# A change to a kernel

A Trainium2 kernel in raw Bass. Each change is traced through the code before it is run; then its result is given, and at the end why.

## The inputs

From the reference program:

~~~python
D_MODEL = 1024
BATCH = 1
SEQ = 512
DEPTH = 2
N_MIXERS = 2
EPS = 1e-6
NEG_INF = -1e30
HG_HEADS = 8
HG_DK = 128
HG_DV = D_MODEL // HG_HEADS
HG_CHUNK = 64
NSA_HEADS = 16
NSA_KV = 4
NSA_GROUP = NSA_HEADS // NSA_KV
NSA_HD = D_MODEL // NSA_HEADS
CMP_LEN = 32
CMP_STRIDE = 16
SEL_LEN = 64
SEL_TOPK = 16
WINDOW = 512
Q_BLOCK = 32
FORCED_SCORE = 1e4
D_FF = 2816
CONV_W = 3
DEPTH_2 = 1
D_MIX = D_MODEL
ATT_WIDTH = D_MIX // 2
POOL_WIDTH = D_MIX - ATT_WIDTH
HEAD_DIM = 64
N_HEADS = ATT_WIDTH // HEAD_DIM
IDX_HEADS = 4
IDX_DIM = 64
IDX_ROPE_DIM = 32
INDEX_TOPK = 256
POOL_WINDOWS = (2, 4, 8, 16)
N_POOL_GROUPS = len(POOL_WINDOWS)
POOL_CH = POOL_WIDTH // N_POOL_GROUPS
ROPE_THETA = 10000.0
NORM_EPS = 1e-6
Q_BLOCK_2 = 128
IN_SPLITS = (ATT_WIDTH, ATT_WIDTH, ATT_WIDTH, IDX_HEADS * IDX_DIM, IDX_DIM, IDX_HEADS, POOL_WIDTH)
IN_COLS = sum(IN_SPLITS)
_drawn_inputs = setup_inputs
def setup_inputs(seed=0):
    out = dict(first_inputs(seed))
    for name, value in second_inputs(seed + 1).items():
        if name != "x":
            out[name + "_2"] = value
    return out
def setup_inputs(seed=0):
    import zlib
    import numpy as np
    out = dict(_drawn_inputs(seed))
    spreads = {}
    factors = {'norm_mix': 4.153,
     'norm_ffn': 4.608,
     'hg_gnorm': 6.855,
     'nsa_cmp_pe': 4.018,
     'ffn_conv_b': 6.146,
     'ffn1_norm_2': 4.722,
     'mix_norm_2': 4.058,
     'q_norm_2': 8.0,
     'k_norm_2': 8.0,
     'ffn2_norm_2': 7.487,
     'pool_scale_2': 2.713}
    for name, (base, spread) in spreads.items():
        noise = np.random.default_rng([zlib.crc32(name.encode()), seed]).standard_normal(out[name].shape)
        drawn = base * np.exp(spread * noise) if base else spread * noise
        out[name] = __import__('jax').numpy.asarray(drawn.astype(out[name].dtype))
    for name, factor in factors.items():
        out[name] = (out[name] * factor).astype(out[name].dtype)
    return out
~~~

## The kernel

This version passes the check below. Parts that the changes do not touch are left out, as marked.

~~~python
import numpy as np
import concourse.bass as bass
import concourse.mybir as mybir
F32 = mybir.dt.float32
F32R = mybir.dt.float32r
I32 = mybir.dt.int32
ALU = mybir.AluOpType
ACT = mybir.ActivationFunctionType
AX = mybir.AxisListType
P = 128
S = 512
D = 1024
KD = D // P
TT = S // P
FF = 2816
KF = FF // P
EPS = 1e-6
# ... lines 18 to 24 stand in the diff
class Engine:
    def __init__(self, prog, name, raw):
        self.prog, self.name, self.e = prog, name, raw
        self.sem = prog.nc.alloc_semaphore("done_" + name)
        self.n = 0
        self.seen = {}
    def did(self, instruction, name=None):
        instruction.then_inc(self.sem, 1)
        self.n += 1
        if name is not None:
            self.prog.events[name] = Event(self, self.n, self.prog.loop)
        return instruction
    def wait(self, *names):
        for name in names:
            self.prog.wait(self, name)
    def reach(self, sem, const, step=0):
        loop = self.prog.loop
        if loop is None or step == 0:
            if const > 0:
                self.e.wait_ge(sem, const)
        else:
            assert const > 0, const
            self.e.wait_ge(sem, loop["i"] * step + const)
            self.settle()
    def settle(self, always=False):
        if (always or self.name in ("scalar", "gpsimd")) and self.prog.loop is not None:
            self.e.sem_inc(self.prog.settled[self.name], 1)
class Program:
    def __init__(self, nc, per_loop):
        self.nc = nc
        self.per_loop = per_loop
        self.learned = {}
        self.events = {}
        self.loop = None
        self.v = Engine(self, "vector", nc.vector)
        self.a = Engine(self, "scalar", nc.scalar)
        self.g = Engine(self, "gpsimd", nc.gpsimd)
        self.p = Engine(self, "tensor", nc.tensor)
        self.s = Engine(self, "sync", nc.sync)
        self.settled = {n: nc.alloc_semaphore("settled_" + n) for n in ("scalar", "gpsimd", "vector", "tensor")}
        self.engines = [self.v, self.a, self.g, self.p, self.s]
    def wait(self, eng, name):
        loop = self.loop
        ev = self.events.get(name)
        here = ev is not None and loop is not None and ev.loop is loop
        if not here:
            if ev is not None:
                const = ev.const
                if ev.loop is not None:
                    L = ev.loop
                    const += (L["count"] - 1) * L["per"][ev.eng.name]
                key = (ev.eng.name, None)
                if eng.seen.get(key, 0) < const:
                    eng.e.wait_ge(ev.eng.sem, const)
                    eng.seen[key] = const
            if loop is not None and name in loop["last"]:
                producer, k = loop["last"][name]
                src = next(x for x in self.engines if x.name == producer)
                self.wait_iter(eng, src, loop["base"][producer] + k - loop["per"][producer])
            return
        self.wait_iter(eng, ev.eng, ev.const)
    def wait_iter(self, eng, src, const):
        loop = self.loop
        key = (src.name, loop["name"])
        if eng.seen.get(key, -10**9) >= const:
            return
        eng.seen[key] = const
        per = loop["per"][src.name]
        if per:
            assert const > 0, (loop["name"], const)
            eng.e.wait_ge(src.sem, loop["i"] * per + const)
            eng.settle()
        elif const > 0:
            eng.e.wait_ge(src.sem, const)
    def run_loop(self, name, count, body):
        base = {e.name: e.n for e in self.engines}
        per, last = self.per_loop.get(name, ({e.name: 0 for e in self.engines}, {}))
        with self.nc.Fori(0, count) as i:
            L = dict(name=name, i=i, count=count, base=base, per=per, last=last)
            self.loop = L
# ... lines 105 to 150 left out
class Kernel:
    def __init__(self, nc, io, const_at, per_loop):
# ... lines 153 to 166 left out
        width = const_at['ones'][0] + P
        self.const = sb("const", [P, width])
# ... lines 169 to 230 left out
            ins = self.nc.tensor.matmul(out, lhsT, rhs, start=start, stop=stop)
            if at == len(items) - 1:
                ins.then_inc(self.s_mm, 1)
            if each_sum and stop:
                if at == len(items) - 1:
                    each_sum(n, lambda e: self.group_done(e, k, step))
                else:
                    self.p.did(ins, f"sum{n}")
                    each_sum(n, lambda e, n=n: e.wait(f"sum{n}"))
                n += 1
    def group_done(self, eng, k, step=0):
        eng.reach(self.s_mm, self.U + k + 1 + SPL, step)
    def mod_unit(self, layer, part, kt, acc, k, step=0):
        m = self.M + k
        raw = self.m_raw[m % 2]
        if m >= 2:
            self.g.reach(self.s_mac, m - 1, step)
        cols = bass.ds(part * D, D) if not isinstance(part, int) else slice(part * D, (part + 1) * D)
        self.nc.gpsimd.dma_start(raw[:, :], self.io["ada_w"][layer, kt * P:(kt + 1) * P, cols]) \
            .then_inc(self.s_m[m % 2], 16)
        self.v.reach(self.s_m[m % 2], 16 * (m // 2 + 1), 8 * step)
        if m >= 1:
            self.v.reach(self.s_mac, m, step)
        if kt == 0:
            ins = self.nc.vector.tensor_scalar(acc, raw[:, :], self.cvec[:, kt:kt + 1], None, ALU.mult)
        else:
            ins = self.nc.vector.scalar_tensor_tensor(acc, raw[:, :], self.cvec[:, kt:kt + 1], acc,
                                                      ALU.mult, ALU.add)
        ins.then_inc(self.s_mac, 1)
    def mod_sums(self, slots, bank):
        self.p.reach(self.s_mac, self.M)
        self.p.wait(f"bank{bank}")
        for j, slot in enumerate(slots):
            for n in range(KD):
                ins = self.nc.tensor.matmul(self.ps[:, bank, j * KD + n:j * KD + n + 1],
                                            self.m_acc[:, slot, n * P:(n + 1) * P],
                                            self.c("ones")[:, 0:1], start=True, stop=True)
        self.p.did(ins, "mod_sum")
    def mod_add(self, layer, parts, bank):
        self.v.wait("mod_sum")
        for j, part in enumerate(parts):
            self.v.did(self.nc.vector.tensor_tensor(self.mod[:, layer, part, :], self.ps[:, bank, j * KD:(j + 1) * KD],
                                                    self.mod_b[:, layer, part, :], ALU.add), f"bank{bank}")
            self.pr.events[f"mod{layer}{part}"] = self.pr.events[f"bank{bank}"]
    def mod_finish(self, layer, part, slot, bank):
        self.mod_sums([slot], bank)
        self.mod_add(layer, [part], bank)
    def group_load(self, k, step, pieces):
        for u in range(4):
            def halves(raw, u=u):
                two = raw[:, :].rearrange("p (kk c) -> p kk c", kk=2)
                for (kk, cols), src in pieces(u):
                    yield two[:, kk, cols], src
            self.load_unit(halves, k + u, step)
    @staticmethod
    def k_tiles(w, u, cols):
        for kk in range(2):
            kt = 2 * u + kk
            width = cols.stop - cols.start if isinstance(cols, slice) else 512
            yield (kk, slice(0, width)), w[kt * P:(kt + 1) * P, cols]
    def feature_products(self, u, banks):
        def products(hi, lo):
            for kk in range(2):
                kt = 2 * u + kk
                for n, b in enumerate(banks):
                    c = kk * 512 + n * P
                    out = self.ps[:, b, :]
                    yield out, hi[:, c:c + P], self.h_hi[:, kt, :], kt == 0, False
                    yield out, hi[:, c:c + P], self.h_lo[:, kt, :], False, False
                    yield out, lo[:, c:c + P], self.h_hi[:, kt, :], False, kt == KD - 1
        return products
    def token_products(self, u, banks, width=512):
        def products(hi, lo):
            for kk in range(2):
                kt = 2 * u + kk
                for t, b in enumerate(banks):
                    out = self.ps[:, b, 0:width]
                    w = slice(kk * 512, kk * 512 + width)
                    tok = slice(t * P, (t + 1) * P)
                    yield out, self.h_hi[:, kt, tok], hi[:, w], kt == 0, False
                    yield out, self.h_lo[:, kt, tok], hi[:, w], False, False
                    yield out, self.h_hi[:, kt, tok], lo[:, w], False, kt == KD - 1
        return products
    def group(self, k, step, banks, pieces, kind="feature", width=512, next_width=None, extra=None,
              each_sum=None):
        self.group_load(k, step, pieces)
        for u in range(4):
            self.p.wait(*([f"h{2 * u}", f"h{2 * u + 1}"]))
            if u == 0:
                self.p.wait(*[f"bank{b}" for b in banks])
            if kind == "feature":
                self.multiply_unit(self.feature_products(u, banks), k + u, step, each_sum if u == 3 else None)
            else:
                self.multiply_unit(self.token_products(u, banks, width), k + u, step)
            w = width if u < 2 else (next_width or 512)
            view = None if w == 512 else (lambda t, w=w: t[:, :].rearrange("p (a b) -> p a b", a=2)[:, :, 0:w])
            self.split_unit(k=k + u + 2, step=step, view=view)
            if extra:
                extra(u)
    def square(self, kt):
        self.a.wait(f"x{kt}", f"sq_used{kt % 2}")
        self.a.did(self.nc.scalar.activation(self.sq[kt % 2][:, :], self.xT[:, kt, :], ACT.Square), f"sq{kt % 2}")
    def square_sum(self, kt):
        self.p.wait(f"sq{kt % 2}")
        if kt == 0:
            self.p.wait("bank0")
        ins = self.nc.tensor.matmul(self.ps[:, 0, :], self.c("ones"), self.sq[kt % 2][:, :],
                                    start=kt == 0, stop=kt == KD - 1)
        self.p.did(ins, f"sq_used{kt % 2}")
        self.summed = kt + 1
    def add_and_square(self, kt, bank, gain, wait):
        wait(self.v)
        self.add_to_x(kt, bank, gain)
        if kt == KD - 1:
            self.warm_ln()
        self.square_next(kt)
    def square_next(self, kt):
        for n in range(self.squared, min(kt + 1, self.summed + 2)):
            self.square(n)
            self.squared = n + 1
        if self.summed <= kt - 3 and self.summed < self.squared:
            self.square_sum(self.summed)
    def warm_ln(self):
        self.a.did(self.nc.scalar.activation(self.small[:, 2:3], self.eps, ACT.Ln))
    def norm(self, scale, bias, need, into_x=False):
        self.norm_sums()
        self.norm_apply(scale, bias, need, into_x)
    def norm_sums(self):
        nc, bank = self.nc, 0
        for kt in range(self.summed, KD):
            if kt >= self.squared:
                self.square(kt)
                self.squared = kt + 1
            if kt + 1 == self.squared < KD:
                self.square(kt + 1)
                self.squared = kt + 2
            self.square_sum(kt)
        self.squared = self.summed = 0
        self.a.wait(f"sq_used{(KD - 1) % 2}")
        self.a.did(nc.scalar.activation(self.rstd[:, :], self.ps[:, bank, :], ACT.Ln, bias=self.eps,
                                        scale=1.0 / D), f"bank{bank}")
        self.a.wait(f"bank{bank}")
        self.a.did(nc.scalar.activation(self.rstd[:, :], self.rstd[:, :], ACT.Exp, scale=-0.5), "rstd")
    def norm_apply(self, scale, bias, need, into_x=False):
        nc = self.nc
        self.a.wait(*need)
        self.v.wait("rstd", *need)
        for kt in range(KD):
            t = self.nt[kt % 4]
            if into_x:
                self.v.did(nc.vector.scalar_tensor_tensor(self.xT[:, kt, :], self.xT[:, kt, :], scale(kt),
                                                          self.rstd[:, :], ALU.mult, ALU.mult), f"x{kt}")
                continue
            self.v.did(nc.vector.scalar_tensor_tensor(t[:, :], self.xT[:, kt, :], scale(kt),
                                                      self.rstd[:, :], ALU.mult, ALU.mult), f"nt{kt % 4}")
            self.a.wait(f"nt{kt % 4}")
            hi = self.h_hi[:, kt, :]
            self.a.did(nc.scalar.activation(hi, t[:, :], ACT.Identity, bias=bias(kt)) if bias else
                       nc.scalar.activation(hi, t[:, :], ACT.Copy), f"hh{kt % 2}")
            if kt:
                self.low_part(kt - 1, bias)
        if not into_x:
            self.low_part(KD - 1, bias)
    def low_part(self, kt, bias):
        nc, t, hi, lo = self.nc, self.nt[kt % 4], self.h_hi[:, kt, :].bitcast(F32), self.h_lo[:, kt, :]
        self.v.wait(f"hh{kt % 2}")
        self.v.did(nc.vector.scalar_tensor_tensor(lo, t[:, :], bias(kt), hi, ALU.add, ALU.subtract) if bias else
                   nc.vector.tensor_tensor(lo, t[:, :], hi, ALU.subtract), f"h{kt}")
    def norm_scratch(self, base, sq=None):
        n = next(self.names)
        self.sq = [self.sb(f"sq{n}_{i}", [P, S], at=(base if sq is None else sq) + i * 2048) for i in range(2)]
        self.nt = [self.sb(f"nt{n}_{i}", [P, S], at=base + (2 + i) * 2048) for i in range(4)]
        self.rstd = self.sb(f"rstd{n}", [P, S], at=base + 6 * 2048)
    def start(self):
        nc, io = self.nc, self.io
        nc.vector.sem_inc(self.s_lo, RAW)
        nc.tensor.sem_inc(self.s_mm, SPL)
        nc.vector.sem_inc(self.v.sem, 8); self.v.n = 8
# ... lines 409 to 523 left out
    def hgrn_in(self):
# ... lines 525 to 528 left out
        def half(gi, k, step, cols, part, acc, more=None):
            banks = range(4 * gi, 4 * gi + 4)
            def extra(u):
# ... lines 532 to 534 left out
            self.group(k, step, banks, lambda u: self.k_tiles(w[0], u, cols), extra=extra)
            self.group_done(a, k + 3, step)
            self.group_done(v, k + 3, step)
            return banks
        for gi in range(2):
            banks = half(gi, 0, 0, slice(D + gi * 512, D + gi * 512 + 512), 2, self.m_acc[:, 0, :])
            for n, b in enumerate(banks):
# ... lines 542 to 549 left out
        def body(i):
            for gi in range(2):
                banks = half(gi, 4 * gi, 8, bass.ds(i * 2048 + gi * 512, 512), i + 3, self.m_acc[:, bass.ds(i + 1, 1), :])
                for n, e in enumerate((a, v, a, v)):
                    dst = self.proj[:, bass.ds(i * 16 + gi * 4 + n, 1), :]
                    src = self.ps[:, banks[n]:banks[n] + 1, :]
                    e.did(nc.scalar.activation(dst, src, ACT.Copy) if e is a
                          else nc.vector.tensor_copy(dst, src), f"bank{banks[n]}")
# ... lines 558 to 567 left out
        for gi in range(2):
            banks = half(gi, 0, 0, slice(3 * D + gi * 512, 3 * D + gi * 512 + 512), 5, self.m_acc[:, 3, :], log_gate)
            for n, b in enumerate(banks):
# ... lines 571 to 783 left out
    def out_proj(self, w, gain, need, extra=None):
# ... lines 785 to 787 left out
        for gi in range(2):
            def beside(u):
                if extra:
                    extra(4 * gi + u)
# ... lines 792 to 795 left out
            self.group(0, 0, range(4 * gi, 4 * gi + 4), lambda u: self.k_tiles(w, u, slice(gi * 512, (gi + 1) * 512)),
                       extra=beside,
# ... lines 798 to 805 left out
    def ffn(self, name, gate_w, up_w, down_w, gain, conv=None, need=(), extra=None, squares=True):
# ... lines 807 to 810 left out
        def up_group(f0, k, step, banks, ex=None):
            def pieces(u):
# ... lines 813 to 816 left out
            self.group(k, step, banks, pieces, extra=ex)
            self.group_done(a, k + 3, step)
            self.group_done(v, k + 3, step)
            def col(tb, f):
                return tb[:, bass.ds(f, 1)] if not isinstance(f, int) else tb[:, f:f + 1]
            def tile(tb, f):
                return tb[:, bass.ds(f, 1), :] if not isinstance(f, int) else tb[:, f:f + 1, :]
            gates = [self.ps[:, banks[j], :] for j in range(2)]
            if conv:
                wt, bias = conv
                for j in range(2):
                    v.wait(f"hid{j}")
                    v.did(nc.vector.tensor_scalar(cb[j][:, :], gates[j], col(wt[:, 2, :], f0 + j),
                                                  col(bias, f0 + j), ALU.mult, ALU.add), f"cv{j}")
                for sh in (1, 2):
                    for j in range(2):
                        v.wait(f"cv{j}")
                        v.did(nc.vector.scalar_tensor_tensor(
                            cb[j][:, sh:S], gates[j][:, 0:S - sh], col(wt[:, 2 - sh, :], f0 + j),
                            cb[j][:, sh:S], ALU.mult, ALU.add), f"cv{j}")
                        self.pr.events[f"bank{banks[j]}"] = self.pr.events[f"cv{j}"]
            for j in range(2):
                if conv:
                    a.wait(f"cv{j}")
                    a.did(nc.scalar.activation(cb[j][:, :], cb[j][:, :], ACT.Silu), f"silu{j}")
                else:
                    a.wait(f"hid{j}")
                    a.did(nc.scalar.activation(cb[j][:, :], gates[j], ACT.Silu), f"silu{j}")
                    self.pr.events[f"bank{banks[j]}"] = self.pr.events[f"silu{j}"]
            for j in range(2):
                v.wait(f"silu{j}")
                v.did(nc.vector.tensor_tensor(cb[j][:, :], cb[j][:, :], self.ps[:, banks[2 + j], :], ALU.mult),
                      f"bank{banks[2 + j]}")
                a.wait(f"bank{banks[2 + j]}")
                a.did(nc.scalar.activation(tile(hid_hi, f0 + j), cb[j][:, :].unsqueeze(1), ACT.Copy), f"hid_hi{j}")
            for j in range(2):
                v.wait(f"hid_hi{j}")
                v.did(nc.vector.tensor_tensor(tile(hid_lo, f0 + j), cb[j][:, :].unsqueeze(1),
                                              tile(hid_hi, f0 + j).bitcast(F32), ALU.subtract), f"hid{j}")
        def body(i):
            for gi in range(2):
                up_group(4 * i + 2 * gi, 4 * gi, 8, range(4 * gi, 4 * gi + 4),
                         (lambda u, gi=gi: extra(i, 4 * gi + u)) if extra else None)
        self.forget("hid0", "hid1")
        self.pr.run_loop(name, KF // 4, body)
        self.U += 8 * (KF // 4)
        if extra:
            self.M += 8 * (KF // 4)
        up_group(KF - 2, 0, 0, range(0, 4))
        self.U += 4
        def down_unit(kt, k, step, start, stop, each_sum=None):
            rows = bass.ds(kt * P, P) if not isinstance(kt, int) else slice(kt * P, (kt + 1) * P)
            def halves(raw):
                for c in range(2):
                    yield raw[:, c * 512:(c + 1) * 512], down_w[rows, c * 512:(c + 1) * 512]
            def products(hi, lo):
                for n in range(KD):
                    out = self.ps[:, n, :]
                    ht = hid_hi[:, bass.ds(kt, 1), :] if not isinstance(kt, int) else hid_hi[:, kt, :]
                    lt = hid_lo[:, bass.ds(kt, 1), :] if not isinstance(kt, int) else hid_lo[:, kt, :]
                    yield out, hi[:, n * P:(n + 1) * P], ht, start, False
                    yield out, hi[:, n * P:(n + 1) * P], lt, False, False
                    yield out, lo[:, n * P:(n + 1) * P], ht, False, stop
            self.load_unit(halves, k, step)
            self.multiply_unit(products, k, step, each_sum)
            self.split_unit(k=k + 2, step=step)
        p.wait("hid0", "hid1", *[f"bank{b}" for b in range(8)])
        for kt in range(2):
            down_unit(kt, 0, 0, kt == 0, False)
            self.U += 1
        def down_body(i):
            for j in range(4):
                down_unit(4 * i + 2 + j, j, 4, False, False)
        n = (KF - 2) // 4 - 1
        self.pr.run_loop(name + "_down", n, down_body)
        self.U += 4 * n
        self.v.wait(*need)
        self.norm_scratch(self.arena, sq=self.arena + 2 * KF * 2048)
        self.squared = self.summed = 0
        for kt in range(4 * n + 2, KF):
            down_unit(kt, 0, 0, False, kt == KF - 1,
# ... lines 898 to 904 stand in the diff
    def attention_scratch(self, tag, at, more):
        self.at_s = [self.sb(f"at_s{j}{tag}", [P, S], at=at + j * 2048 if j < 4 else more + (j - 4) * 2048)
                     for j in range(6)]
# ... lines 908 to 914 stand in the diff
            sc, mxc = self.at_s[j][:, 0:w], mx[:, j:j + 1]
            p.wait(f"sc_read{jp}", *B["ready"])
            p.settle(True)
            for n, (qq, kk) in enumerate(B["qk"]):
                ins = nc.tensor.matmul(self.ps[:, jp, 0:w], qq, kk, start=n == 0, stop=n == len(B["qk"]) - 1)
            p.did(ins, f"qk{jp}")
            B["after_q"]()
            v.wait(f"qk{jp}", f"pt{j}", *B["bias_ready"])
            v.settle(True)
            v.did(nc.vector.tensor_tensor_reduce(sc, self.ps[:, jp, 0:w], B["bias"], 1.0, -3e38,
                                                 ALU.add, ALU.max, mxc), f"sc_read{jp}")
            v.wait(f"sc_read{jp}")
            v.did(nc.vector.tensor_scalar(mxc, mxc, -1.0, None, ALU.mult), f"mx{j}")
            a.wait(f"mx{j}")
            a.did(nc.scalar.activation(sc, sc, ACT.Exp, bias=mxc, accum_out=B["rs"]), f"exp{j}")
            B["exp"] = self.pr.events[f"exp{j}"]
        def turn(m, B):
            j, jp, w = m % 6, m % 2, B["n"] * P
            p.wait(f"exp{j}", f"pt_read{jp}")
            for s in range(B["n"]):
                ins = nc.tensor.transpose(self.ps[:, 2 + jp, s * P:(s + 1) * P], self.at_s[j][:, s * P:(s + 1) * P],
                                          self.c("ident"))
            p.did(ins, f"pt{j}")
            self.pr.events[f"ptb{jp}"] = self.pr.events[f"pt{j}"]
            e = v if m % 3 == 0 else a
            e.wait(f"pt{j}", f"pv{jp}")
            dst, src = self.at_t[jp][:, 0:w], self.ps[:, 2 + jp, 0:w]
            e.did(nc.vector.tensor_copy(dst, src) if e is v else nc.scalar.activation(dst, src, ACT.Copy),
                  f"pt_read{jp}")
        def values(m, B):
            jp = m % 2
            p.wait(f"pt_read{jp}", *B["out_ready"])
            for s in range(B["n"]):
                ins = nc.tensor.matmul(B["out"], self.at_t[jp][:, s * P:(s + 1) * P], B["v"](s),
                                       start=s == 0, stop=s == B["n"] - 1)
            p.did(ins, f"pv{jp}")
            self.pr.events["pv"] = self.pr.events[f"pv{jp}"]
            self.pr.events["exp_of_block"] = B["exp"]
            B["done"]()
        for m in range(len(blocks) + TURN + 1):
            if m < len(blocks):
                blocks[m]["before"]()
                scores(m, blocks[m])
            if 0 <= m - TURN < len(blocks):
                turn(m - TURN, blocks[m - TURN])
            if m > TURN:
                values(m - TURN - 1, blocks[m - TURN - 1])
    ATTEND_EVENTS = [n + str(j) for n in ("pt", "ptb", "pt_read", "sc_read", "pv", "exp", "qk", "mx") for j in range(6)]
    def forget(self, *names):
        for n in names:
            self.pr.events.pop(n, None)
    def nsa_weights(self):
        nc, io = self.nc, self.io
        self.w1 = self.sb("nsa_w1", [64, 2, 32, 64], at=self.arena + 74752)
        self.w2 = self.small[0:64, 64:192].rearrange("p (a b) -> p a b", a=2)
        self.pe_rows = self.small[0:64, 192:256]
        for kv in range(2):
            nc.scalar.dma_start(self.w1[:, kv, :, :], io["nsa_cmp_w1"][0, kv].rearrange("(l d) h -> d l h", d=64)) \
                .then_inc(self.s_c2, 16)
            nc.scalar.dma_start(self.w2[:, kv, :], io["nsa_cmp_w2"][0, kv]).then_inc(self.s_c2, 16)
        nc.scalar.dma_start(self.pe_rows, io["nsa_cmp_pe"][0].rearrange("a l d -> (a l) d")).then_inc(self.s_c2, 16)
        self.n_c2 += 5 * 16
    def nsa_in(self):
        nc, v, a, w = self.nc, self.v, self.a, self.io["nsa_w_in"][0]
        ar = self.arena
        self.nq = self.sb("nsa_q", [64, 16, S], at=ar)
        self.nk = self.sb("nsa_k", [P, 8, S], F32R, at=ar + 32768)
        self.nk_lo = self.sb("nsa_k_lo", [64, 8, S], F32R, at=self.m_at + 12288)
        self.nc_kv = self.sb("nsa_ckv", [64, 8, S], at=ar + 49152)
        self.nv = self.sb("nsa_v", [P, TT, S], at=ar + 65536)
        self.gate = self.sb("nsa_gate", [P, TT, 48], at=ar + 73728)
        def cols(a0, n=512):
            return slice(a0, a0 + n)
        def strided(off):
            def pieces(u):
                for kk in range(2):
                    kt = 2 * u + kk
                    src = w[kt * P:(kt + 1) * P, 1536:2560].rearrange("p (b c) -> p b c", b=2)[:, :, off:off + 256]
                    yield (kk, slice(0, 512)), src
            return pieces
        groups = [("feature", lambda u: self.k_tiles(w, u, cols(1024)), [(self.nc_kv, n) for n in range(4)]),
                  ("feature", lambda u: self.k_tiles(w, u, cols(0)), [(self.nq, n) for n in range(4)]),
                  ("feature", lambda u: self.k_tiles(w, u, cols(512)), [(self.nq, n) for n in range(4, 8)]),
                  ("feature", strided(0), [(self.nk, n) for n in range(4)]),
# ... lines 999 to 1005 left out
        for gi, (kind, pieces, dsts) in enumerate(groups):
            banks = range(4 * (gi % 2), 4 * (gi % 2) + 4)
            self.group(0, 0, banks, pieces, kind=kind, width=48 if gi == 5 else 512,
                       extra=(lambda u, gi=gi: beside[gi][u]()) if gi in beside else None)
            self.group_done(a, 3)
            self.group_done(v, 3)
            for n, b in enumerate(banks):
# ... lines 1013 to 1025 left out
                elif kind == "feature":
# ... lines 1027 to 1287 left out
    def dsa_in(self):
# ... lines 1289 to 1299 left out
        groups = [("token", 1536, 324, self.ti), ("token", 0, 512, self.tq), ("token", 512, 512, self.tk),
                  ("token", 1024, 512, self.tv), ("feature", 1860, 512, self.u)]
# ... lines 1302 to 1314 left out
        for gi, (kind, c0, width, dst) in enumerate(groups):
            banks = range(4 * (gi % 2), 4 * (gi % 2) + 4)
            self.group(0, 0, banks, lambda u: self.k_tiles(w, u, slice(c0, c0 + width)), kind=kind, width=width,
                       extra=(lambda u, gi=gi: beside[gi][u]()) if gi in beside else None)
            for n, b in enumerate(banks):
# ... lines 1320 to 1322 left out
                src = self.ps[:, b, 0:width]
# ... lines 1324 to 1431 left out
        a.did(nc.scalar.activation(ss, ss, ACT.Exp, scale=-0.5), "sln")
# ... lines 1433 to 1443 left out
        for step in range(4):
# ... lines 1445 to 1462 left out
            def queries(head):
                j = head % 2
                q1 = self.qT[:, bass.ds(HEADS * i + head, 1), :]
                a.wait(f"q_used{j}")
                a.did(nc.scalar.activation(qst[j][0:64, :].unsqueeze(1), q1, ACT.Copy), f"q_hi{j}")
                v.wait(f"q_hi{j}")
                v.did(nc.vector.tensor_tensor(qst[j][64:P, :].unsqueeze(1), q1, qst[j][0:64, :].bitcast(F32).unsqueeze(1),
                                              ALU.subtract), f"qst{j}")
            for head in range(HEADS):
                j = head % 2
                def combine(j=j, head=head):
                    v.wait("exp_of_block")
                    v.did(nc.vector.reciprocal(fac[:, j, :], rs[:, j, :]), "fac")
                    v.wait("fac", "pv")
                    v.did(nc.vector.tensor_tensor(o_tok[:, :, bass.ds(64 * HEADS * i + 64 * head, 64)],
                                                  self.ps[:, 4 + j, 0:256].rearrange("p (t d) -> p t d", t=TT),
                                                  fac[:, j, :].unsqueeze(2).broadcast_to([P, TT, 64]), ALU.mult),
                          f"bank{4 + j}")
                def used(j=j):
                    self.pr.events[f"q_used{j}"] = self.pr.events["qk1"]
                for t in range(TT):
                    before = nothing
                    if t == 1 and head + 1 < HEADS:
                        before = lambda head=head: queries(head + 1)
                    elif t == 0 and head == 0:
                        before = lambda: queries(0)
                    blocks.append(dict(
                        n=t + 1, qk=[(qst[j][:, t * P:(t + 1) * P], self.kT[:, bass.ds(HEADS * i + head, 1), 0:(t + 1) * P]),
                                     (qst[j][0:64, t * P:(t + 1) * P],
                                      self.kT_lo[:, bass.ds(HEADS * i + head, 1), 0:(t + 1) * P])],
                        bias=self.mask[:, off[t]:off[t] + (t + 1) * P], bias_ready=(), ready=(f"qst{j}",),
                        v=lambda s, head=head: self.tv[:, s, bass.ds(64 * HEADS * i + 64 * head, 64)],
                        out=self.ps[:, 4 + j, t * 64:t * 64 + 64], out_ready=(f"bank{4 + j}",),
                        rs=rs[:, j, t:t + 1], before=before,
                        after_q=used if t == TT - 1 else nothing,
                        done=combine if t == TT - 1 else nothing))
            self.attend(blocks, mxs)
        self.pr.run_loop("dsa_heads", 8 // HEADS, body)
        for e in (a, v, p):
            e.wait("bank4", "bank5", "qst0", "qst1", "pv")
        v.wait("pl")
        for n in range(4):
            d, uu = bufs[n % 2][:, n, :], self.u[:, n, :]
            v.did(nc.vector.tensor_tensor(d[:, 0:16], d[:, 0:16], self.c2["corr"][:, n * 16:(n + 1) * 16],
                                          ALU.mult), f"pc{n}")
        for n in range(4):
            d, uu = bufs[n % 2][:, n, :], self.u[:, n, :]
            v.wait(f"pc{n}")
            v.did(nc.vector.scalar_tensor_tensor(uu, d, 1.0 / (2 << n), uu, ALU.mult, ALU.subtract), f"pooled{n}")
        for e in (a, v):
            e.wait("pooled3")
        self.token_to_h(o_tok, 0, 4)
        p.wait("pooled3")
        for n in range(4):
            b = 4 + n
            p.wait(f"bank{b}")
            p.did(nc.tensor.matmul(self.ps[:, b, :], self.pool_w[:, n, :], self.u[:, n, :], start=True, stop=True), f"pw{n}")
            v.wait(f"pw{n}")
            v.did(nc.vector.tensor_scalar(self.u[:, n, :], self.ps[:, b, :], self.pool_scale[:, n:n + 1], None,
                                          ALU.mult), f"bank{b}")
            a.wait(f"bank{b}")
            a.did(nc.scalar.activation(self.h_hi[:, 4 + n, :], self.u[:, n, :], ACT.Copy), f"hh{n}")
            v.wait(f"hh{n}")
            v.did(nc.vector.tensor_tensor(self.h_lo[:, 4 + n, :], self.u[:, n, :], self.h_hi[:, 4 + n, :].bitcast(F32),
                                          ALU.subtract), f"h{4 + n}")
    def store_x(self):
        nc = self.nc
        ot = self.sb("out_tok", [P, TT, D], at=self.arena)
        out = self.io["out"].rearrange("b (t p) d -> p (b t) d", p=P)
        for t in range(TT):
            for half in range(2):
                b = (2 * t + half) % 8
                self.p.wait(f"bank{b}", *[f"x{n}" for n in range(KD)])
                for j in range(4):
                    kt = half * 4 + j
                    ins = nc.tensor.transpose(self.ps[:, b, j * P:(j + 1) * P], self.xT[:, kt, t * P:(t + 1) * P],
                                              self.c("ident"))
                self.p.did(ins, "xo")
                self.v.wait("xo")
                self.v.did(nc.vector.tensor_copy(ot[:, t, half * 512:(half + 1) * 512], self.ps[:, b, :]), "ot")
# ... lines 1543 to 1550 stand in the diff
    K.s_c2 = nc.alloc_semaphore("phase_constants_landed")
    K.n_c2 = 0
    def phase_constants(base, names):
        K.c2 = {}
        for n in names:
            o, w = K.const_at[n]
            t = K.sb(f"c2_{n}", [P, w], at=base)
            base += w * 4
            nc.scalar.dma_start(t[:, :], K.io["const2"][:, o:o + w]).then_inc(K.s_c2, 16)
            K.n_c2 += 16
            K.c2[n] = t[:, :]
    K.phase_constants = phase_constants
    K.start()
    K.lower_bounds()
    phase_constants(K.arena + 81920, [f"level{m}" for m in range(8)] + ["restart"])
    K.prologue()
    K.modulation_scales(0)
    K.norm_apply(lambda kt: K.mod[:, 0, 1, kt:kt + 1], lambda kt: K.mod[:, 0, 0, kt:kt + 1], ("ms01", "mod00"))
    K.hgrn_in()
    K.hgrn_mix()
    K.mod_add(0, range(2, 6), 7)
    K.modulation_scales(0)
    K.v.wait("mod_sum")
# ... lines 1574 to 1581 stand in the diff
    K.v.wait("mod_sum")
    K.ffn("ffn_a", K.io["ffn_w_up"][0][:, 0:FF], K.io["ffn_w_up"][0][:, FF:2 * FF], K.io["ffn_w_down"][0],
          lambda kt: K.mod[:, 0, 5, kt:kt + 1], conv=K.conv[0], need=("mod05",),
          extra=lambda i, m: K.mod_unit(1, i, m, K.m_acc[:, bass.ds(i, 1), :], m, 8))
# ... lines 1586 to 1593 stand in the diff
    K.nsa_weights()
    K.norm_apply(lambda kt: K.mod[:, 1, 1, kt:kt + 1], lambda kt: K.mod[:, 1, 0, kt:kt + 1], ("ms11", "mod10"))
    K.mod_sums(range(2, 5), 6)
    K.mod_add(1, range(2, 5), 6)
    K.modulation_scales(1)
    K.nsa_in()
# ... lines 1600 to 1617 stand in the diff
    K.dsa_weights()
    K.norm_apply(lambda kt: K.norms["mix_norm_2"][:, kt:kt + 1], None, ())
    K.dsa_in()
    K.dsa_mix()
    K.norm_scratch(K.arena)
    K.out_proj(K.io["w_out_2"][0], lambda kt: 1.0, ())
# ... lines 1624 to 1630 stand in the diff
    from concourse.bass_utils import run_bass_kernel_spmd
    table, const_at = constants()
    small = const_at["ones"][0] + P
    arrays = {"const": np.ascontiguousarray(table[:, :small]), "const2": table}
    arrays.update({n: np.ascontiguousarray(a) for n, a in inputs.items()})
    def build(per_loop):
        nc = bacc.Bacc("TRN2", target_bir_lowering=False, num_devices=1)
        io = {}
        for n, a in arrays.items():
            io[n] = nc.dram_tensor("in_" + n, a.shape, mybir.dt.from_np(a.dtype), kind="ExternalInput").ap()
        io["out"] = nc.dram_tensor("out", _OUT, F32, kind="ExternalOutput").ap()
        return nc, program(nc, io, const_at, per_loop)
    _, counts = build({})
    nc, _ = build(counts)
    r = run_bass_kernel_spmd(nc, [{"in_" + n: a for n, a in arrays.items()}], core_ids=[0])
    return r.results[0]["out"]
~~~

## The check

Each version is built for the chip and then run in the instruction-level simulator with its race detector on. The run must end, and the outputs must be finite and agree with the reference within bounds. A version can fail by a data race, a semaphore race, a deadlock, NaN or inf, wrong values, a read of memory that it has not written, or a refusal by the build. The simulator fills memory that was never written with NaN and refuses most reads of bytes that still belong to an earlier tile. The race detector takes semaphore waits and drains, with what follows from them, as order. Queue order serves between TensorE's matmuls and transposes, except in the row-tile case below; on another engine it does not order a compute instruction's write after an earlier compute instruction's read, whatever the distance. It also counts as data races, when nothing orders them, two engines on one PSUM bank and 32-partition quadrant, reads included; two matmuls from different row tiles of one tiling mode into one bank and quadrant; and two Pool instructions in which different Q7 cores both read or both write the same 16 partitions, the cores being counted from each operand's start partition. A wait on an engine's compute instruction covers its earlier compute instructions. Most reads of SBUF or PSUM bytes last written under another tensor's name are refused, padding included.

## Change 1, to the kernel above

~~~diff
--- before.py
+++ after.py
@@ -18,7 +18,6 @@
 NEG = -1e30
 RAW = 4
 SPL = 2
-STOP = 99
 class Event:
     def __init__(self, eng, const, loop=None):
         self.eng, self.const, self.loop = eng, const, loop
@@ -898,7 +897,7 @@
                       None if kt < KF - 1 else lambda n, wait: self.add_and_square(n, n, gain, wait)
                       if squares else (wait(self.v), self.add_to_x(n, n, gain)))
             self.U += 1
-    def finish_early(self):
+    def finish(self):
         self.store_x()
         self.pr.learned["units"] = self.U
         return self.pr.learned
@@ -908,7 +907,7 @@
         self.at_t = [self.sb(f"at_t{j}{tag}", [P, S], at=at + (4 + j) * 2048) for j in range(2)]
         return at + 6 * 2048
     def attend(self, blocks, mx):
-        TURN = 3
+        TURN = 4
         nc, v, a, p = self.nc, self.v, self.a, self.p
         def scores(m, B):
             j, jp, w = m % 6, m % 2, B["n"] * P
@@ -1543,8 +1542,6 @@
             self.s.wait("ot")
             nc.sync.dma_start(out[:, t:t + 1, :], ot[:, t:t + 1, :]).then_inc(self.s_out, 16)
         nc.sync.wait_ge(self.s_out, 16 * TT)
-def bass_part(i):
-    return i
 def program(nc, io, const_at, per_loop):
     K = Kernel(nc, io, const_at, per_loop)
     K.names = iter(range(100))
@@ -1574,8 +1571,6 @@
     K.norm_scratch(K.arena)
     K.out_proj(K.io["hg_w_out"][0], lambda kt: K.mod[:, 0, 2, kt:kt + 1], ("mod02",),
                extra=lambda u: K.mod_unit(1, 5, u, K.m_acc[:, 0, :], u))
-    if STOP < 2:
-        return K.finish_early()
     K.M += 8
     K.norm(lambda kt: K.mod[:, 0, 4, kt:kt + 1], lambda kt: K.mod[:, 0, 3, kt:kt + 1], ("ms04", "mod03"))
     K.mod_finish(1, 5, 0, 0)
@@ -1586,8 +1581,6 @@
     for part in range(2):
         K.mod_finish(1, part, part, 4 + part)
     K.modulation_scales(1)
-    if STOP < 3:
-        return K.finish_early()
     K.norm_sums()
     K.a.wait("rstd")
     phase_constants(K.arena + 91136, ["dist", "dist_c", "slope", "seen"])
@@ -1600,18 +1593,12 @@
     K.nsa_mix()
     K.norm_scratch(K.arena)
     K.out_proj(K.io["nsa_w_out"][0], lambda kt: K.mod[:, 1, 2, kt:kt + 1], ("mod12",))
-    if STOP < 4:
-        return K.finish_early()
     K.norm(lambda kt: K.mod[:, 1, 4, kt:kt + 1], lambda kt: K.mod[:, 1, 3, kt:kt + 1], ("ms14", "mod13"))
     K.ffn("ffn_b", K.io["ffn_w_up"][1][:, 0:FF], K.io["ffn_w_up"][1][:, FF:2 * FF], K.io["ffn_w_down"][1],
           lambda kt: K.mod[:, 1, 5, kt:kt + 1], conv=K.conv[1], need=("mod15",))
-    if STOP < 5:
-        return K.finish_early()
     K.norm(lambda kt: K.norms["final_norm"][:, kt:kt + 1], None, (), into_x=True)
     K.norm(lambda kt: K.norms["ffn1_norm_2"][:, kt:kt + 1], None, ())
     K.ffn("ffn_c", K.io["ffn1_w_gate_2"][0], K.io["ffn1_w_up_2"][0], K.io["ffn1_w_down_2"][0], lambda kt: 0.5)
-    if STOP < 6:
-        return K.finish_early()
     K.norm_sums()
     K.a.wait("rstd")
     phase_constants(K.arena + 91904, ["cos", "sin", "cos_i", "sin_i", "tri", "corr"])
@@ -1624,7 +1611,7 @@
     K.norm(lambda kt: K.norms["ffn2_norm_2"][:, kt:kt + 1], None, ())
     K.ffn("ffn_d", K.io["ffn2_w_gate_2"][0], K.io["ffn2_w_up_2"][0], K.io["ffn2_w_down_2"][0], lambda kt: 0.5,
           squares=False)
-    return K.finish_early()
+    return K.finish()
 _OUT = (1, S, D)
 def kernel(**inputs):
     import concourse.bacc as bacc
~~~

### Trace

1. Hunks in order.
 - `STOP = 99` goes: a Python constant.
 - `finish_early` becomes `finish`: a method name over the same body.
 - `TURN = 3` becomes `TURN = 4` in `attend`. It touches the issue order of `scores`, `turn` and `values`, and with it `at_s`, `at_t`, PSUM banks 0 to 5, the `mx` columns, `rs`, and the events `pt`, `pt_read`, `sc_read`, `pv`, `exp`, `qk`, `mx`.
 - `bass_part` goes: an identity function.
 - Five `if STOP < n: return K.finish_early()` blocks go, and the last line returns `K.finish()`.

2. The removed names. With STOP at 99 none of `STOP < 2` to `STOP < 6` was true, so the guarded returns never ran and no wait or instruction leaves with them. The only printed call after the change, `return K.finish()`, matches `def finish(self)`. `store_x()` and the `learned["units"]` write are the same, so `_, counts = build({})` still gets its dictionary. `bass_part` has no caller in the printed lines; whether an omitted line calls it cannot be seen. These hunks alter no machine instruction.

3. The new schedule. At trip m the code issues `scores(m)`, `turn(m-4)`, then `values(m-5)` when `m > 4`. For N blocks, `range(N + 5)` ends at m = N+4, which issues `turn(N)` not at all and `values(N-1)`. The first `values(0)` falls on m = 5. Every block gets all three stages, and the last is drained.

4. Does the six-slot `at_s` ring still hold? `scores(m)` writes slot m%6 after `v.wait(..., f"pt{j}", ...)`. Block m-6 was transposed in `turn(m-6)`, issued at trip m-2. For m = 6, `pt0` is set at trip 4, two trips before. For m = 8, `pt2` is set at trip 6. The wait names the right instruction. The `mx` column m%6 is read by the Exp of block m-6, which the transpose waited on through `exp{j}`, so the same wait covers it. At `turn(4)` on trip 8, `exp4` still belongs to block 4, because block 10 is the next to use that name.

5. Does the two-slot `at_t` ring hold? `turn(M)` is issued at trip M+4 and waits `pv{jp}` for block M-2; `values(M-2)` is issued at trip M+3. `values(M-1)` comes after `turn(M)` on trip M+4 and uses the other parity. Banks 2 and 3 are protected by `pt_read{jp}` of M-2, and banks 0 and 1 by `sc_read{jp}` of m-2. These relative distances are the same at both lags.

6. Can the queues close a cycle? On trip 8 TensorE issues the score product of block 8 (needs `sc_read0` of block 6), the transposes of block 4 (need `exp4`), and the value products of block 3 (need its `pt_read1`, issued at trip 7). The vector engine waits `qk0` of block 8 and `pt2` from trip 6. Every named event comes from an earlier trip or an earlier stage of the same trip. No cycle results.

7. What outlives a block by head rather than by block? In the printed DSA caller, `rs=rs[:, j, t:t + 1]` with `j = head % 2`, so the row sums have two head slots of four columns. The scalar Exp writes them through `accum_out=B["rs"]`. The reader is `combine`: `v.wait("exp_of_block")`, then `nc.vector.reciprocal(fac[:, j, :], rs[:, j, :])`, called from `done` on the head's block t = 3.
 - Head 0 has blocks 0 to 3, head 1 has 4 to 7, head 2 has 8 to 11.
 - At lag 3, `values(3)` and so head 0's reciprocal are issued at trip 7; block 8's scores follow at trip 8.
 - At lag 4, `values(3)` is issued at trip 8, after `scores(8)`.
 So at trip 8 the Exp of block 8, head 2, j = 0, t = 0, writes `rs[:, 0, 0]` before head 0's reciprocal of `rs[:, 0, :]` is issued.

8. Does any wait order that pair? The scalar Exp of block 8 has only `a.wait(f"mx{j}")`, with j = 2. At lag 3 this was enough: the vector's `mx2` stood after the reciprocal in the vector's order, and a wait on an engine's compute instruction covers its earlier compute instructions. At lag 4 `mx2` stands before the reciprocal, so it no longer covers it.
 In the other direction, the reciprocal waits `exp_of_block`, which `values(3)` set to `B["exp"]` of block 3, an Exp five blocks older than the writer. Between them on that trip, `turn(4)` goes to the scalar engine since 4%3 = 1, so it adds no vector wait. Exp 8 and the reciprocal sit on two engines with nothing between them. The Trainium skill's big-picture page says the engines run in parallel and meet only through semaphores.

9. Is head 2 in the same `attend` call? `for head in range(HEADS)` fills `blocks`, and the loop runs `8 // HEADS` times. The value of `HEADS` is in omitted lines. With two heads per body, the last block is 7 and `combine` for head 0 falls on trip 8 with no `scores(8)`, so the overlap never forms; on the next loop trip, `scores(0)` has vector work after both reciprocals, and its `mx0` covers them. With four or eight heads it forms on the first body. The printed form `j = head % 2`, and `before` loading `queries(head + 1)` only when `head + 1 < HEADS`, suit a count above two but do not prove it.

10. Other head-lifetime storage in DSA. `qst[j]` is reloaded after `q_used{j}`, taken from `qk1` at the t = 3 scores, which does not depend on the lag. The output banks 4 and 5 wait `bank{4 + j}`: head 2's first `values(8)` is at trip 13, and head 0's `combine` has issued at trip 8. `fac[:, j, :]` is written and read by the vector engine, with `v.wait("fac", "pv")` between, and head 2's reuse comes after head 0's product on trip 16, behind later vector waits. Only `rs` loses its margin. The NSA caller's blocks are left out, so its row-sum and bias lifetimes cannot be checked.

11. Weighing. Removal of the STOP blocks is inert. The lag change keeps every ring inside `attend`, and the riskiest access is the Exp's accumulator write into `rs[:, j, 0]` for head h+2 against head h's reciprocal, exactly one trip too early. No printed line closes it unless a body holds only two heads. The forecast is a data race on `rs`, with wrong softmax factors behind it, and substantial doubt left by the unseen `HEADS`.

Verdict before the run: it fails with a data race (chance of passing: 39 in 100).

### Result

The version failed with a data race.

~~~text
RaceCondition: Single-core race (core 0)
WRITE(d_st_15373) without proper synchronization with prior op READ(d_st_15373) which is DVE instruction #1928, but this WRITE is only synchronized with DVE instructions through #1927.
Prior Instruction I-15794 : DVE Reciprocal out=[dt.float32@d_st_15373_set+16:[[32, 128], [1, 4]]] in=[dt.float32@d_st_15373_set+8:[[32, 128], [1, 4]]]  update:S[done_vector]++1
Current Instruction I-15774 : ACT Activation out=[dt.float32@at_s2d_15364_set:[[512, 128], [1, 128]], dt.float32@d_st_15373_set+8:[[32, 128], [1, 1]]] in=[dt.float32@at_s2d_15364_set:[[512, 128], [1, 128]], dt.float32@d_st_15373_set+2:[[32, 128], [1, 1]], 1, 0] func=ActivationFunctionType.Exp  update:S[done_scalar]++1
~~~

## Trying a fix

Steps 7 and 8 found this fault. DVE #1928 is the `Reciprocal` reading `rs` at `d_st_15373_set+8`; the ACT `Exp` of slot `at_s2` writes that column, synchronized only through #1927. The reciprocal must again be issued before `scores(8)`.

~~~diff
--- before.py
+++ after.py
@@ -957,4 +957,7 @@
             if 0 <= m - TURN < len(blocks):
                 turn(m - TURN, blocks[m - TURN])
+                if "turned" in blocks[m - TURN]:
+                    self.pr.events["exp_of_block"] = blocks[m - TURN]["exp"]
+                    blocks[m - TURN]["turned"]()
             if m > TURN:
                 values(m - TURN - 1, blocks[m - TURN - 1])
@@ -1470,7 +1473,8 @@
             for head in range(HEADS):
                 j = head % 2
-                def combine(j=j, head=head):
+                def invert(j=j):
                     v.wait("exp_of_block")
                     v.did(nc.vector.reciprocal(fac[:, j, :], rs[:, j, :]), "fac")
+                def combine(j=j, head=head):
                     v.wait("fac", "pv")
                     v.did(nc.vector.tensor_tensor(o_tok[:, :, bass.ds(64 * HEADS * i + 64 * head, 64)],
@@ -1494,4 +1498,5 @@
                         out=self.ps[:, 4 + j, t * 64:t * 64 + 64], out_ready=(f"bank{4 + j}",),
                         rs=rs[:, j, t:t + 1], before=before,
+                        turned=invert if t == TT - 1 else nothing,
                         after_q=used if t == TT - 1 else nothing,
                         done=combine if t == TT - 1 else nothing))
~~~

Head 0's reciprocal now follows `turn(3)` on trip 7, so `mx2` of block 8 stands after it on the vector engine and the Exp's wait covers the read. `combine` on trip 8 still waits `fac`; head 2 rewrites `fac` only on trip 15, behind later `sc_read` waits. The vector instruction count stays the same, and blocks without `turned` are untouched. The risk left is a second race that the first one hid, which looks small. Chance of passing: 87 in 100.

The patched version passed the check.

The pass confirms that issuing the reciprocal after `turn(3)` removes the race, with `TURN = 4` kept; the patched version was not run on a chip. The patch cures the fault; its cost is that head 0's reciprocal, with its wait for block 3's Exp, stands one trip earlier in the vector engine's order than in change 1. "The reciprocal must again be issued before `scores(8)`" is too strong: a third head slot in `rs`, whose size is left out, would also separate the accesses.

## Why change 1 failed

The rule, from the message and the check, is that a wait on an engine's compute instruction covers that instruction and the engine's earlier compute instructions, not a later one. Before the change the reciprocal stood ahead of the `mx` negation that the next writer of its slot waited for, so that wait covered it.

The architecture page says engines run in parallel and meet only through semaphores, so on a chip the reciprocal could read head 2's sum. Not run there.

The trace in hindsight. Steps 7 and 8 decided it, and they hold. Step 9 rested on the left-out value of `HEADS`; the result settles it as above two, since block 8 stands in the same body as head 0. The doubt about `HEADS` in step 11 is settled with it. The trace left the NSA caller unchecked, but the patched version passes with `TURN = 4` and leaves that caller's blocks as they were, so the check finds no fault there at the new lag.

To carry over. When a software-pipeline lag in a block loop grows, check also the storage that rotates by a larger unit, such as per-head row sums, and recount whether the writer's waits still cover the last read: through the reader itself, a later compute instruction or drain of its engine, or a chain of waits.
